# A change to a kernel

A Trainium2 kernel in Tile for eight cores. Each change is traced through the code before it is run; then its result is given, and at the end why.

## The inputs

From the reference program:

~~~python
D_MODEL = 1024
BATCH = 1
SEQ = 1024
DEPTH = 2
GRID_W = 64
CTX_LEN = 256
N_MIXERS = 4
MIX_CONV = 0
MIX_POOL = 1
MIX_MLA = 2
MIX_CHUNK = 3
BRANCH = D_MODEL
EPS = 1e-6
CONV_WIDTH = 31
POOL_WINDOWS = (2, 4, 8, 16)
POOL_GROUP = BRANCH // len(POOL_WINDOWS)
MLA_HEADS = D_MODEL // 128
MLA_NOPE = 128
MLA_ROPE = 64
MLA_V = 128
MLA_Q_RANK = 3 * D_MODEL // 8
MLA_KV_RANK = D_MODEL // 4
MLA_KVC = MLA_KV_RANK + MLA_ROPE
MLA_SCALE = (MLA_NOPE + MLA_ROPE) ** -0.5
ROPE_THETA = 10000.0
Q_BLOCK = 128
CHUNK = 128
CHUNK_GROUPS = 8
CHUNK_GC = BRANCH // CHUNK_GROUPS
kernel_name = 'hybrid_interleaved_diffusion_block'
_drawn_inputs = setup_float32
def setup_float32(seed: int = 0) -> dict:
    key = jax.random.key(0)
    ks = iter(jax.random.split(key, 40))
    def nrm(shape, s):
        return jax.random.normal(next(ks), shape, jnp.float32) * s
    nA, nB, nC, nD = (_n_layers_of(k) for k in range(N_MIXERS))
    D, E = D_MODEL, BRANCH
    HQK = MLA_HEADS * (MLA_NOPE + MLA_ROPE)
    HKV = MLA_HEADS * (MLA_NOPE + MLA_V)
    HV = MLA_HEADS * MLA_V
    return {
        'x': nrm((BATCH, SEQ, D), 1.0),
        'c': nrm((BATCH, D), 1.0),
        'ctx': nrm((BATCH, CTX_LEN, D), 1.0),
        'c_ctx': nrm((D,), 1.0),
        'norm_g': 1.0 + nrm((DEPTH, D), 0.05),
        'w_mod': nrm((DEPTH, D, 3 * D), 0.5 * D ** -0.5),
        'b_mod': nrm((DEPTH, 3 * D), 0.01),
        'cv_w_in': nrm((nA, D, 3 * E), D ** -0.5),
        'cv_dw': nrm((nA, CONV_WIDTH, E), CONV_WIDTH ** -0.5),
        'cv_db': nrm((nA, E), 0.01),
        'cv_ln_g': 1.0 + nrm((nA, E), 0.05),
        'cv_ln_b': nrm((nA, E), 0.01),
        'cv_w_out': nrm((nA, E, D), E ** -0.5),
        'pl_w_in': nrm((nB, D, 2 * E), D ** -0.5),
        'pl_w_grp': nrm((nB, len(POOL_WINDOWS), POOL_GROUP, POOL_GROUP), POOL_GROUP ** -0.5),
        'pl_scale': 1.0 + nrm((nB, E), 0.05),
        'pl_w_out': nrm((nB, E, D), E ** -0.5),
        'ml_w_in': nrm((nC, D, MLA_KVC + MLA_Q_RANK + HV), D ** -0.5),
        'ml_q_norm': 1.0 + nrm((nC, MLA_Q_RANK), 0.05),
        'ml_kv_norm': 1.0 + nrm((nC, MLA_KV_RANK), 0.05),
        'ml_w_uq': nrm((nC, MLA_Q_RANK, HQK), MLA_Q_RANK ** -0.5),
        'ml_w_ukv': nrm((nC, MLA_KV_RANK, HKV), MLA_KV_RANK ** -0.5),
        'ml_nope_norm': 1.0 + nrm((nC, 2, MLA_NOPE), 0.05),
        'ml_rope_norm': 1.0 + nrm((nC, 2, MLA_ROPE), 0.05),
        'ml_w_out': nrm((nC, HV, D), HV ** -0.5),
        'ch_w_in': nrm((nD, D, 3 * E), D ** -0.5),
        'ch_ln_g': 1.0 + nrm((nD, E), 0.05),
        'ch_ln_b': nrm((nD, E), 0.01),
        'ch_w_s': nrm((nD, CHUNK_GROUPS, CHUNK, CHUNK), CHUNK ** -0.5),
        'ch_b_s': 1.0 + nrm((nD, CHUNK, CHUNK_GROUPS), 0.05),
        'ch_w_out': nrm((nD, E, D), E ** -0.5),
    }
def setup_float32(seed=0):
    import zlib
    import numpy as np
    out = dict(_drawn_inputs(seed))
    spreads = {}
    factors = {'norm_g': 3.738,
     'b_mod': 6.801,
     'cv_db': 8.0,
     'cv_ln_g': 8.0,
     'cv_ln_b': 33.185,
     'pl_scale': 6.262}
    for name, (base, spread) in spreads.items():
        noise = np.random.default_rng([zlib.crc32(name.encode()), seed]).standard_normal(out[name].shape)
        drawn = base * np.exp(spread * noise) if base else spread * noise
        out[name] = jnp.asarray(drawn.astype(out[name].dtype))
    for name, factor in factors.items():
        out[name] = (out[name] * factor).astype(out[name].dtype)
    return out
def setup_inputs():
    return {k: jnp.asarray(v).astype(jnp.bfloat16) for k, v in setup_float32(0).items()}
~~~

## The kernel

This version passes the check below.

~~~python
import numpy as np
import ml_dtypes
import concourse.bass as bass
from concourse import mybir
from concourse.libnrt import PhysicalAddress, get_dma_mask_from_physical, logical_to_physical_core_id
BF = mybir.dt.bfloat16
F32 = mybir.dt.float32
ACT = mybir.ActivationFunctionType
ALU = mybir.AluOpType
AX = ("core_a", "core_b", "hbm")
EPS = 1e-6
P = 128
H = 144
def input_shard_spec():
    return {
        "x": (None, AX, None),
        "w_mod": (None, None, AX),
        "b_mod": (None, AX),
        "cv_dw": (None, None, AX),
        "cv_db": (None, AX),
    }
def _consts():
    bf = ml_dtypes.bfloat16
    cm = np.zeros((P, 256), np.float32)
    cm[:, :P] = np.eye(P)
    cm[np.arange(P), P + np.arange(P) % 32] = 1
    L = 1024
    tab = np.zeros((8, P, 544), np.float32)
    for core in range(8):
        t = core * P + np.arange(P)
        for g in range(4):
            h = 1 << g
            tab[core, :, g * P:(g + 1) * P] = 1.0 / (np.minimum(t + h, L) - np.maximum(t - h, 0))
        for w in range(2):
            i = core * P - 8 + 16 * w + np.arange(P)
            tab[core, :, 512 + w] = (i >= 0) & (i < L)
        for i in range(8):
            if core > 0:
                tab[core, (core - 1) * 16 + 8 + i, 514 + i] = 1
            if core < 7:
                tab[core, (core + 1) * 16 + i, 522 + i] = 1
    return cm.astype(bf), tab.reshape(8 * P, 544).astype(bf)
def kernel(tc, ins, outs):
    nc = tc.nc
    out = outs[0]
    cm_np, tab_np = _consts()
    cm_d = nc.inline_tensor(cm_np, name="cmask")
    tab_d = nc.inline_tensor(tab_np, name="ctab")
    G8 = [list(range(8))]
    V, S, T, PL = nc.vector, nc.scalar, nc.tensor, nc.gpsimd
    dma = nc.sync.dma_start
    dma2 = nc.scalar.dma_start
    pools = [tc.tile_pool(name="sb", bufs=1), tc.tile_pool(name="ps", bufs=8, space=bass.MemoryType.PSUM)]
    sb, pp = [p.__enter__() for p in pools]
    def st(shape, dt=BF, name=None, tag=None):
        return sb.tile(shape, dt, name=name, tag=tag or name)
    def ps(dt=F32, name="psb"):
        return pp.tile([P, 512 if dt == F32 else 1024], dt, name=name, tag="ps")
    def after(a, b, sync=False):
        cls = mybir.DependencyClass.Sync if sync else mybir.DependencyClass.NoSync
        tc.add_manual_dep(a.ins, b.ins.name, mybir.DependencyInfo(cls, mybir.DependencyReason.DATA), reason="order")
        return a
    vrc = st([8, P], BF, "vrc")
    vra = st([22, P], BF, "vra")
    cm = st([P, 256], BF, "cm")
    xo = st([P, 1024], BF, "xo")
    wm = [st([P, 8, 384], BF, f"wm{i}") for i in range(2)]
    wmr = [ins["w_mod"][i].rearrange("(k p) n -> p k n", p=P) for i in range(2)]
    dma(out=xo[:], in_=ins["x"][0])
    dma2(out=cm[:], in_=cm_d[:, :])
    dma(out=wm[0][:], in_=wmr[0])
    dma(out=vrc[:], in_=ins["c"][0].rearrange("(k p) -> k p", p=P))
    ident = cm[:, 0:P]
    mask = cm[:, P:P + 32]
    ones = st([P, P], BF, "ones")
    V.memset(ones[:], 1.0)
    onesf = st([P, P], F32, "onesf")
    PL.memset(onesf[:], 1.0)
    nhalf = st([P, 2], F32, "nhalf")
    V.memset(nhalf[:], -0.5)
    warm = st([P, 1], BF, "warm")
    S.activation(warm[:], ones[:, 0:1], ACT.Silu)
    dma(out=vra[0:16, :], in_=ins["norm_g"][:, :].rearrange("a (k p) -> (a k) p", p=P))
    dma(out=vra[16:22, :], in_=ins["b_mod"][:, :].rearrange("a (m p) -> (a m) p", p=P))
    xe = st([16, 1024], BF, "xe")
    pid = nc.sync.partition_id()
    w0 = st([P, 8, 3, P], BF, "w0")
    wi = ins["cv_w_in"][0].rearrange("(k p) n -> p k n", p=P)
    def load_w0(j):
        return dma(out=w0[:, :, j, :], in_=wi[:, :, bass.ds(pid * P + j * 1024, P)])
    load_w0(1)
    dma(out=xe[0:8, :], in_=ins["x"][0, 0:8, :])
    dma(out=xe[8:16, :], in_=ins["x"][0, 120:128, :])
    vrb = st([32, P], BF, "vrb")
    PL.memset(vrb[:], 0.0)
    dwr = st([31, P], BF, "dwr")
    dma(out=dwr[:], in_=ins["cv_dw"][0])
    dma(out=vrb[0:8, :], in_=ins["cv_ln_g"][0].rearrange("(k p) -> k p", p=P))
    dma(out=vrb[8:16, :], in_=ins["cv_ln_b"][0].rearrange("(k p) -> k p", p=P))
    dma(out=vrb[24:25, :], in_=ins["cv_db"][:, :])
    marks = st([P, 16], BF, "marks")
    nmark = [0]
    def mark():
        n = nmark[0]
        nmark[0] += 1
        return after(PL.memset(marks[0:1, n:n + 1], 0.0), cc.last_trigger)
    xg = [st([P, 8, 2, P], BF, f"xg{i}") for i in range(4)]
    modg = [st([P, 8, 3], F32, f"modg{i}") for i in range(2)]
    edg = st([P, 1024], BF, "edg")
    sgr = st([P, 8, H], BF, "sgr")
    yrx = st([P, 8, H + 4], BF, "yrx")
    V.memset(yrx[:], 1.0)
    yr = yrx[:, :, 2:H + 2]
    shared = xg + modg + [edg, sgr, yrx]
    ctx = tc.collective(replica_groups=G8, shared_outs=[t[:] for t in shared], sems=len(shared) + 4)
    cc = ctx.__enter__()
    sem = {id(t): s for t, s in zip(shared, cc.sems)}
    fsem = cc.sems[len(shared):]
    def gather(dst, src, pat):
        inc = cc.remote_dma_broadcast_einops(dst[:], src, remote_sem=sem[id(dst)], repeat=pat)
        cc.wait_inc(sem[id(dst)], inc, acquire=[dst[:]])
        return mark()
    def a2a(dst, src_tile):
        src = src_tile[:]
        src = bass.AP(src.tensor, src.offset, [list(src.ap[0]), [P, 8], [1, H]])
        view = dst[:, :, 2:H + 2] if dst is yrx else dst[:]
        inc = cc.remote_dma_broadcast_einops(view, src, remote_sem=sem[id(dst)],
                                             rearrange="R p S f -> S p R f")
        cc.wait_inc(sem[id(dst)], inc, acquire=[dst[:]])
        return mark()
    def spin(n, src, dep=None, w=512):
        pj = ps(F32, "pj")
        for _ in range(n):
            r = T.matmul(pj[:, 0:w], ident, src, start=True, stop=True)
            if dep is not None:
                after(r, dep)
        return r
    ss2 = st([P, 2], F32, "ss2")
    ssx = st([P, 1], F32, "ssx")
    junk = st([P, 512], BF, "junk")
    junk2 = st([P, 512], BF, "junk2")
    S.activation(junk[:], xo[:, 0:512], ACT.Square, scale=1.0 / 32, accum_out=ss2[:, 0:1])
    V.scalar_tensor_tensor(junk2[:], xo[:, 512:1024], 1.0 / 1024, xo[:, 512:1024], ALU.mult, ALU.mult, accum_out=ss2[:, 1:2])
    rx = st([P, 1], F32, "rx")
    rxo = V.scalar_tensor_tensor(rx[:], ss2[:, 0:1], EPS, ss2[:, 1:2], ALU.add, ALU.add)
    PL.tensor_tensor(rx[:], rx[:], nhalf[:, 0:1], ALU.pow)
    xh = st([P, 1024], BF, "xh")
    xs = st([P, 8, P], BF, "xs")
    xT = st([P, 8, H], BF, "xT")
    tpx = ps(BF, "tpx")
    pch = [None]
    def pc(r):
        if pch[0] is not None:
            after(r, pch[0])
        pch[0] = r
        return r
    def warmup(n, w):
        pj = ps(F32, "pj")
        for _ in range(n):
            pc(T.matmul(pj[:, 0:w], ident, xo[:, 0:w], start=True, stop=True))
    for k in range(8):
        t = T.transpose(tpx[:, k * P:(k + 1) * P], xo[:, k * P:(k + 1) * P], ident)
        if k == 0:
            after(t, rxo, True)
        pc(t)
    warmup(1, 256)
    def prep_x(i):
        c = slice(256 * i, 256 * i + 256)
        V.tensor_scalar(xh[:, c], xo[:, c], rx[:], None, ALU.mult)
        tp = ps(BF, "tp")
        for j in range(2):
            pc(T.transpose(tp[:, j * P:(j + 1) * P], xh[:, (2 * i + j) * P:(2 * i + j + 1) * P], ident))
        return tp
    def send_x(i, tp, dep=None):
        r = (S.copy if i == 1 else V.tensor_copy)(xs[:, 2 * i:2 * i + 2, :].rearrange("p k f -> p (k f)"), tp[:, 0:256])
        if dep is not None:
            after(r, dep, True)
        return gather(xg[i], xs[:, 2 * i:2 * i + 2, :], "R p k f -> S p R k f")
    cp0 = send_x(0, prep_x(0))
    warmup(1, 256)
    tv = ps(BF, "tv")
    pc(T.transpose(tv[:, 0:8], vrc[:, :], ident[0:8, 0:8]))
    vecc = st([P, 8], F32, "vecc")
    V.tensor_copy(vecc[:], tv[:, 0:8])
    tva = ps(BF, "tva")
    pc(T.transpose(tva[:, 0:22], vra[:, :], ident[0:22, 0:22]))
    sc_ = st([P, 8], BF, "silc")
    vec = st([P, 22], F32, "vec")
    V.tensor_copy(vec[:], tva[:, 0:22])
    silc = S.activation(sc_[:], vecc[:], ACT.Silu)
    after(S.copy(xT[:, :, 8:136], tpx[:, :].rearrange("p (k f) -> p k f", k=8)), silc)
    tp1 = prep_x(1)
    tp2 = prep_x(2)
    mods = [st([P, 3], F32, f"mods{i}") for i in range(2)]
    def mod(i, w, dep=None, vdep=None):
        pm = ps(F32, "pm")
        for m in range(3):
            for k in range(8):
                r = T.matmul(pm[:, 32 * m:32 * m + w], wm[i][:, k, m * P:(m + 1) * P], sc_[:, k:k + 1].broadcast_to([P, w]),
                             start=k == 0, stop=k == 7, skip_group_check=True)
                if dep is not None:
                    after(r, dep)
                else:
                    pc(r)
                    if m == 1 and k == 7:
                        pmm1 = r
        m = V.tensor_tensor(mods[i][:], pm[:, 0:96:32], vec[:, 16 + 3 * i:19 + 3 * i], ALU.add)
        if vdep is not None:
            after(m, vdep)
        gather(modg[i], mods[i][:], "R p m -> S p R m")
        return (r if dep is not None else pmm1), m
    def mod_vec(i, dep=None):
        A = st([P, 8], F32, f"A{i}")
        mg = modg[i][:].rearrange("p r m -> p (r m)")
        a = V.scalar_tensor_tensor(A[:], mg[:, 8:16], 1.0, vec[:, 8 * i:8 + 8 * i], ALU.add, ALU.mult)
        if dep is not None:
            after(a, dep)
        return A, mg[:, 0:8], mg[:, 16:24]
    pmm, modv = mod(0, 24)
    A0, sh0, gt0 = mod_vec(0)
    after(load_w0(0), pmm, True)
    tp3 = prep_x(3)
    send_x(1, tp1, modv)
    send_x(2, tp2, modv)
    cp3 = send_x(3, tp3, modv)
    gather(edg, xe[:], "R p f -> S (R p) f")
    after(load_w0(2), cp3, True)
    warmup(1, 512)
    pdw = ps(F32, "pdw")
    for p in range(4):
        for j in range(4):
            pc(T.matmul(pdw[32 * p:32 * p + 32, 8 * j:8 * j + 8], dwr[:, 32 * j:32 * j + 32], ident[0:31, p:32:4],
                        start=True, stop=True, tile_position=(0, 32 * p), skip_group_check=True))
    warmup(4, 512)
    lasttp = pch[0]
    after(dma(out=wm[1][:], in_=wmr[1]), cp3, True)
    tab = st([P, 544], BF, "tab")
    after(dma(out=tab[:], in_=tab_d[bass.ds(pid * P, P), :]), cp3, True)
    sel = tab[:, 514:530]
    wo0 = st([P, 8, 1024], BF, "wo0")
    wo1 = st([P, 8, 1024], BF, "wo1")
    wpl = st([P, 8, 2048], BF, "wpl")
    wgrp = st([P, 4, 2, 256], BF, "wgrp")
    plsb = st([P, 1024], BF, "plsb")
    wo0r = ins["cv_w_out"][0].rearrange("(k p) n -> p k n", p=P)
    wo1r = ins["pl_w_out"][0].rearrange("(k p) n -> p k n", p=P)
    wplr = ins["pl_w_in"][0].rearrange("(k p) n -> p k n", p=P)
    for hh in range(2):
        s4 = slice(4 * hh, 4 * hh + 4)
        after(dma(out=wo0[:, s4, :], in_=wo0r[:, s4, :]), cp3, True)
    after(dma(out=wpl[:, 0:2, 0:1024], in_=wplr[:, 0:2, 0:1024]), cp3, True)
    sh0b = st([P, 8], BF, "sh0b")
    V.tensor_copy(sh0b[:], sh0)
    w0s = st([P, 3, 8, P], BF, "w0s")
    def scale_w0(j, k0=0, k1=8, dep=None):
        for k in range(k0, k1):
            w = V.tensor_scalar(w0s[:, j, k, :], w0[:, k, j, :], A0[:, k:k + 1], None, ALU.mult)
            if j == 2:
                after(w, dep or bacp)
        return w
    bias0 = st([P, 3], F32, "bias0")
    scale_w0(1)
    lasts0 = scale_w0(0)
    onw = st([P, 512], BF, "onw")
    PL.memset(onw[:], 1.0)
    pin = [[ps(F32, "pin") for _ in range(2)] for _ in range(2)]
    def inproj(acc, j, h, i, last=True):
        r = None
        for kk in range(2):
            k = 2 * i + kk
            r = T.matmul(acc[:, :], w0s[:, j, k, :], xg[i][:, 4 * h:4 * h + 4, kk, :], start=k == 0, stop=last and k == 7)
        return r
    def inproj_h(h, i):
        inproj(pin[h][1], 1, h, i)
        r = inproj(pin[h][0], 0, h, i, False)
        if i == 3:
            r = T.matmul(pin[h][0][:, :], dba[:], onw[:], start=False, stop=True)
        return r
    pb0 = ps(F32, "pb0")
    def bias_mm(n, j, dep):
        for k in range(8):
            m = T.matmul(pb0[:, n:n + 1], w0[:, k, j, :], sh0b[:, k:k + 1], start=k == 0, stop=k == 7, skip_group_check=True)
            after(m, dep)
        return m
    for h in range(2):
        r = after(inproj(pin[h][1], 1, h, 0), lasttp)
    tvb = ps(BF, "tvb")
    after(T.transpose(tvb[:, 0:32], vrb[:, :], ident[0:32, 0:32]), r)
    pinb = bias_mm(0, 1, r)
    for h in range(2):
        pin0 = inproj(pin[h][0], 0, h, 0, False)
    pin1 = bias_mm(2, 0, pin0)
    for i in (1, 2):
        for h in range(2):
            inproj_h(h, i)
    V.tensor_scalar(bias0[:, 0:1], pb0[:, 0:1], 0.5, None, ALU.mult)
    V.tensor_copy(bias0[:, 2:3], pb0[:, 2:3])
    dba = st([P, P], BF, "dba")
    bacp = V.tensor_scalar(dba[:], ident, bias0[:, 2:3], None, ALU.mult)
    vecb = st([P, 32], F32, "vecb")
    V.tensor_copy(vecb[:], tvb[:, 0:32])
    lng, lnb, db = vecb[:, 0:8], vecb[:, 8:16], vecb[:, 24:25]
    dwt = st([P, 4, 8], BF, "dwt")
    S.copy(dwt[:].rearrange("p j q -> p (j q)"), pdw[:, 0:32])
    w4 = st([P, 4, 8, 32], BF, "w4")
    for j in range(4):
        after(V.tensor_tensor(w4[:, j], dwt[:, j, :].unsqueeze(2).broadcast_to([P, 8, 32]),
                              mask.unsqueeze(1).broadcast_to([P, 8, 32]), ALU.mult), lasts0)
    scale_w0(2, 0, 4)
    inproj_h(0, 3)
    lastb1 = inproj(pin[1][1], 1, 1, 3)
    YW = 1024 + 32
    y4 = st([P, 4, YW], BF, "y4")
    PL.memset(y4[:, :, 0:16], 0.0)
    PL.memset(y4[:, :, 1024:YW], 0.0)
    th = st([P, 1024], BF, "th")
    ygp = st([P, 4 + 1024 + 8], BF, "ygp")
    PL.memset(ygp[:, 0:4], 0.0)
    PL.memset(ygp[:, 1028:1036], 0.0)
    sgp = st([P, 1024 + 16], BF, "sgp")
    ycp = st([P, 1024 + 16], BF, "ycp")
    for t in (sgp, ycp):
        PL.memset(t[:, 0:8], 0.0)
        PL.memset(t[:, 1032:1040], 0.0)
    def glu(h):
        sl = slice(512 * h, 512 * h + 512)
        a = S.activation(th[:, sl], pin[h][1][:, :], ACT.Tanh, scale=0.5, bias=bias0[:, 0:1])
        d = V.scalar_tensor_tensor(ygp[:, 4 + 512 * h:516 + 512 * h], th[:, sl], 1.0, pin[h][0][:, :], ALU.add, ALU.mult)
        return a, d
    def rep_mm(acc, j, n0, off, n):
        for p in range(4):
            rows = slice(0, P) if n < 512 else slice(32 * j, 32 * j + 32)
            m = T.matmul(acc[32 * p:32 * p + 32, n0:n0 + n], ident[rows, 32 * j:32 * j + 32], ygp[rows, off + p:off + p + n],
                         start=True, stop=True, tile_position=(rows.start, 32 * p), skip_group_check=True)
            after(m, order[0])
        return m
    pgc = {}
    def gmm(h, ks, dep):
        if h not in pgc:
            pgc[h] = ps(F32, "pgc")
        for k in ks:
            m = T.matmul(pgc[h][:, :], w0s[:, 2, k, :], xg[k // 2][:, 4 * h:4 * h + 4, k % 2, :], start=k == 0, stop=k == 7)
            after(m, dep)
        return m
    def gact(h):
        return after(S.activation(sgp[:, 8 + 512 * h:520 + 512 * h], pgc[h][:, :], ACT.Silu, bias=bias0[:, 1:2]), lastcp)
    def evict(h, pys, plan, adep, vdep):
        for j in range(4):
            dst = y4[:, j, 12 + 512 * h:524 + 512 * h]
            if plan[j] == "A":
                adep = after(S.copy(dst, pys[j][:, :]), adep)
            else:
                vdep = after(V.tensor_copy(dst, pys[j][:, :]), vdep)
        return adep, vdep
    order = [gmm(0, range(2), lastb1)]
    _, lastd = glu(0)
    pys = [ps(F32, "py") for _ in range(4)]
    for j in range(4):
        lastrep = rep_mm(pys[j], j, 0, 1, 512)
    for kk in range(2):
        after(T.matmul(pin[1][0][:, :], w0s[:, 0, 6 + kk, :], xg[3][:, 4:8, kk, :], start=False, stop=False), lastrep)
    lastab = after(T.matmul(pin[1][0][:, :], dba[:], onw[:], start=False, stop=True), lastrep)
    bias_mm(1, 2, lastab)
    lasta, d1 = glu(1)
    lastcp, lastd = evict(0, pys, "AAAV", lasta, lastd)
    after(d1, lastd)
    order[0] = gmm(0, range(2, 3), lastab)
    order[0], _ = mod(1, 1, order[0], d1)
    pys = [ps(F32, "py") for _ in range(4)]
    for j in range(4):
        lastrep = rep_mm(pys[j], j, 0, 513, 512)
    lastcp, lastd = evict(1, pys, "VAVA", lastcp, d1)
    order[0] = lastrep
    for c0, cn in ((0, 480), (480, 272), (752, 272)):
        pc = ps(F32, "pc")
        for q in range(8):
            for j in range(4):
                lastc = T.matmul(pc[32 * j:32 * j + 32, 0:cn], w4[:, j, q, :], y4[:, j, c0 + 4 * q:c0 + 4 * q + cn],
                                 start=q == 0, stop=q == 7, tile_position=(0, 32 * j))
                after(lastc, order[0])
        if c0 == 0:
            py = ps(F32, "py")
            order[0] = lastc
            for j in range(4):
                order[0] = rep_mm(py, j, 4 * j, 1025, 4)
            lastd = after(V.tensor_copy(y4[:, :, 1036:1040], py[:, 0:16].rearrange("p (j c) -> p j c", j=4)), lastd)
            lastd = after(V.tensor_copy(bias0[:, 1:2], pb0[:, 1:2]), lastd)
            scale_w0(2, 4, 8, lastd)
        if c0 == 480:
            yev = V.tensor_scalar(ycp[:, 8 + c0:8 + c0 + cn], pc[:, 0:cn], 0.5, db, ALU.mult, ALU.add)
        else:
            S.activation(ycp[:, 8 + c0:8 + c0 + cn], pc[:, 0:cn], ACT.Identity, scale=0.5, bias=db)
    evm = a2a(yrx, ycp)
    gmm(0, range(3, 8), lastc)
    gact(0)
    g1m = gmm(1, range(4), lastc)
    gt1 = modg[1][:].rearrange("p r m -> p (r m)")[:, 16:24]
    dgt = st([P, 8, P], BF, "dgt")
    after(V.tensor_tensor(dgt[:], ident.unsqueeze(1).broadcast_to([P, 8, P]), gt1.unsqueeze(2).broadcast_to([P, 8, P]), ALU.mult), yev)
    gtb = st([P, 1024], BF, "gtb")
    idA, idB = ident, cm[:, 112:128]
    def gram(pq, src, k):
        a, b = src[:, k, 0:P], src[:, k, 16:H]
        T.matmul(pq[:, 0:P], a, a, start=k == 0, stop=k == 7, skip_group_check=True)
        return T.matmul(pq[:, P:H], b, src[:, k, P:H], start=False, stop=k == 7, skip_group_check=True)
    ids = st([P, P], BF, "ids")
    after(V.tensor_scalar(ids[:], ident, 1.0 / 1024, None, ALU.mult), lasts0)
    def diag_of(pq, dst, add):
        V.scalar_tensor_tensor(junk[:, P:H], pq[:, P:H], 1024 * add, ids[:, 112:128], ALU.add, ALU.mult, accum_out=dst[:, 1:2])
        V.scalar_tensor_tensor(junk[:, 0:P], pq[:, 0:P], 1024 * add, ids[:], ALU.add, ALU.mult, accum_out=dst[:, 0:1])
    val = st([P, 2], F32, "val")
    after(V.tensor_copy(val[:], tab[:, 512:514]), yev)
    drsb = []
    def spread(col, dt, name, dep=None, vdep=None, adep=None):
        d = st([P, H], dt, name)
        v = V.tensor_scalar(d[:, 0:P], idA, col[:, 0:1], None, ALU.mult)
        if vdep is not None:
            after(v, vdep)
        if adep is None:
            PL.tensor_scalar(d[:, P:H], idB, col[:, 1:2], None, ALU.mult)
        else:
            drsb.append(after(S.activation(d[:, P:H], idB, ACT.Copy, scale=col[:, 1:2]), adep))
        pb = ps(F32, "pb")
        r = T.matmul(pb[:, 0:H], (ones if dt == BF else onesf)[:], d[:], start=True, stop=True)
        if dep is not None:
            after(r, dep)
        return pb[:, 0:H], r
    pgr = ps(F32, "pgr")
    for r in range(8):
        m = T.matmul(pgr[:, 0:P + 1], yrx[:, r, 2:P + 2], yrx[:, r, 1:P + 2], start=r == 0, stop=r == 7, skip_group_check=True)
        after(m, g1m)
        lastgr = T.matmul(pgr[:, P + 1:H + 2], yrx[:, r, 18:H + 2], yrx[:, r, P + 2:H + 3], start=False, stop=r == 7,
                          skip_group_check=True)
    gmm(1, range(4, 8), lastgr)
    g1a = gact(1)
    mu = st([P, 2], F32, "mu")
    m2 = st([P, 2], F32, "m2")
    rs = st([P, 2], F32, "rs")
    V.tensor_scalar(mu[:], pgr[:, 0:H + 2:H + 1], 1.0 / 1024, None, ALU.mult)
    V.scalar_tensor_tensor(m2[:], mu[:], 1.0, mu[:], ALU.mult, ALU.mult)
    diag_of(pgr[:, 1:H + 1], rs, EPS)
    for w in range(2):
        eps = V.tensor_scalar(rs[:, w:w + 1], rs[:, w:w + 1], m2[:, w:w + 1], EPS, ALU.subtract, ALU.max)
    rsp = PL.tensor_tensor(rs[:], rs[:], nhalf[:], ALU.pow)
    evg = a2a(sgr, sgp)
    after(cc.last_trigger, rsp)
    gtcs = []
    pmu, pbm = spread(mu, BF, "dmu", None, eps)
    mub = st([P, H], BF, "mub")
    mubc = V.tensor_copy(mub[:], pmu)
    for h in range(2):
        pgt = ps(F32, "pgt")
        after(T.matmul(pgt[:, :], ones[:], dgt[:, 4 * h:4 * h + 4, :], start=True, stop=True), pbm)
        gtc = S.copy(gtb[:, 512 * h:512 * h + 512], pgt[:, :])
        gtcs.append(gtc)
    u = st([P, 8, H], BF, "u")
    def u_sub(q, E):
        s2 = slice(2 * q, 2 * q + 2)
        return E.tensor_tensor(u[:, s2], yr[:, s2], mub[:].unsqueeze(1).broadcast_to([P, 2, H]), ALU.subtract)
    prs, pbr = spread(rs, BF, "drs", None, mubc, g1a)
    u_sub(0, V)
    u_sub(1, V)
    after(u_sub(2, PL), evg)
    after(u_sub(3, PL), evg)
    for g in gtcs:
        after(g, drsb[0])
    rsb = st([P, H], BF, "rsb")
    rsc = V.tensor_copy(rsb[:], prs)
    ph = ps(F32, "ph")
    for k in range(8):
        m = T.matmul(ph[:, 16 * k:16 * k + 16], edg[:, k * P:(k + 1) * P], sel, start=True, stop=True)
        after(m, pbr)
    spin(4, w0s[:, 0, 0:4, :], pbr)
    z = st([P, 8, H], BF, "z")
    po = [ps(F32, "po") for _ in range(3)]
    def reg(banks, d, w):
        return banks[d // 3][:, (d % 3) * w:(d % 3 + 1) * w]
    vchain = [rsc]
    achain = [gtcs[-1]]
    def vc(x):
        vchain[0] = after(x, vchain[0])
        return x
    def ac(x):
        achain[0] = after(x, achain[0])
    def z_mult(q):
        s2 = slice(2 * q, 2 * q + 2)
        if q == 0:
            for k in range(2):
                vc(V.tensor_tensor(u[:, k, :], u[:, k, :], rsb[:], ALU.mult))
        else:
            vc(V.tensor_tensor(u[:, s2], u[:, s2], rsb[:].unsqueeze(1).broadcast_to([P, 2, H]), ALU.mult))
        if q % 2:
            for k in (2 * q, 2 * q + 1):
                vc(V.tensor_scalar(u[:, k, :], u[:, k, :], lng[:, k:k + 1], lnb[:, k:k + 1], ALU.mult, ALU.add))
            ac(S.activation(z[:, s2], u[:, s2], ACT.Silu))
        else:
            for k in (2 * q, 2 * q + 1):
                ac(S.activation(z[:, k, :], u[:, k, :], ACT.Silu, scale=lng[:, k:k + 1], bias=lnb[:, k:k + 1]))
    def z_gate(k0, k1):
        zl = V.tensor_tensor(z[:, k0:k1], z[:, k0:k1], sgr[:, k0:k1], ALU.mult)
        vc(zl)
        kd = [(k, d) for k in range(k0, k1) for d in range(8)]
        if k1 == 8:
            kd = [(k, d) for ds in ((0, 1, 2), (3, 4, 5), (6, 7)) for k in (6, 7) for d in ds]
        for k, d in kd:
            if 1:
                T.matmul(reg(po, d, H), wo0[:, k, d * P:(d + 1) * P], z[:, k, :], start=k == 0 and d % 3 == 0, stop=k == 7,
                         skip_group_check=True)
        return zl
    z_mult(0)
    z_mult(1)
    z_gate(0, 1)
    z_gate(1, 2)
    z_mult(2)
    z_gate(2, 4)
    z_mult(3)
    z_gate(4, 6)
    zl = z_gate(6, 8)
    A1, sh1, _ = mod_vec(1, zl)
    x1a = st([P, 8, H], BF, "x1a")
    x1n = st([P, 8, P + 4], BF, "x1n")
    after(V.tensor_copy(x1n[:, :, P:P + 1], sh1.unsqueeze(2)), zl)
    ph3 = ph[:, 0:P].rearrange("p (k f) -> p k f", k=8)
    after(V.tensor_copy(xT[:, :, 0:8], ph3[:, :, 0:8]), zl)
    xtc = after(V.tensor_copy(xT[:, :, 136:144], ph3[:, :, 8:16]), zl)
    after(dma(out=wgrp[:], in_=ins["pl_w_grp"][0].rearrange("g (c p) n -> p g c n", p=P)), evm, True)
    after(dma(out=plsb[:], in_=ins["pl_scale"][:, :].broadcast_to([P, 1024])), evm, True)
    for hh, k0, k1, dep in ((0, 2, 3, evm), (0, 3, 4, evg), (0, 4, 8, evg), (1, 0, 4, evg), (1, 4, 8, evg)):
        after(dma(out=wpl[:, k0:k1, 1024 * hh:1024 * hh + 1024], in_=wplr[:, k0:k1, 1024 * hh:1024 * hh + 1024]), dep, True)
    after(dma(out=wo1[:, 4:8, :], in_=wo1r[:, 4:8, :]), evg, True)
    for hh in range(2):
        c5 = slice(512 * hh, 512 * hh + 512)
        after(dma(out=wo1[:, 0:4, c5], in_=wo1r[:, 0:4, c5]), evg, True)
    for g in range(4):
        after(V.tensor_tensor(wgrp[:, g], wgrp[:, g], plsb[:, 256 * g:256 * g + 256].unsqueeze(1).broadcast_to([P, 2, 256]),
                              ALU.mult), xtc)
    x1t = st([P, 8, H], BF, "x1t")
    GW = P + 1
    pv = {g: ps(F32, "pv") for g in (1, 3, 2, 0)}
    pr = ps(F32, "pr")
    def v_mm(g, ks):
        for k in ks:
            for n in range(2):
                c = 2 * g + n
                m = T.matmul(pv[g][:, n * H:(n + 1) * H], wpl[:, k, c * P:(c + 1) * P], x1a[:, k, :],
                             start=k == 0 and n == 0, stop=k == 7, skip_group_check=True)
        return m
    for d in range(8):
        V.scalar_tensor_tensor(x1t[:, d, :], reg(po, d, H), gt0[:, d:d + 1], xT[:, d, :], ALU.mult, ALU.add)
        S.activation(x1a[:, d, :], x1t[:, d, :], ACT.Copy, scale=A1[:, d:d + 1])
        gram(pr, x1t, d)
        if d >= 5:
            for g in (1, 3, 2, 0):
                v_mm(g, (d - 5,))
    for g in (1, 3, 2, 0):
        v_mm(g, (3,))
    x1r = st([P, 1024], BF, "x1r")
    r1 = st([P, 2], F32, "r1")
    diag_of(pr, r1, EPS)
    V.tensor_scalar(r1[:, 1:2], r1[:, 1:2], EPS, None, ALU.max)
    PL.tensor_tensor(r1[:], r1[:], nhalf[:], ALU.pow)
    dr1 = st([P, H], BF, "dr1")
    V.tensor_scalar(dr1[:, 0:P], idA, r1[:, 0:1], val[:, 0:1], ALU.mult, ALU.mult)
    V.tensor_scalar(dr1[:, P:H], idB, r1[:, 1:2], val[:, 1:2], ALU.mult, ALU.mult)
    v_mm(1, range(4, 8))
    lastv = v_mm(3, range(4, 8))
    pb1 = ps(F32, "pb1")
    after(T.matmul(pb1[:, 0:H], ones[:], dr1[:], start=True, stop=True), lastv)
    r1b = st([P, H], BF, "r1b")
    V.tensor_copy(r1b[:], pb1[:, 0:H])
    for g in (2, 0):
        v_mm(g, range(4, 8))
    bias1 = st([P, 8], F32, "bias1")
    sg1 = st([P, 8, P], BF, "sg1")
    vt = st([P, 8, H], BF, "vt")
    vr = st([P, 8, H], BF, "vr")
    s_a = st([P, 8, H], BF, "s_a")
    s_b = st([P, 8, H], BF, "s_b")
    pd = st([P, 8, P], BF, "pd")
    def v_evict(g):
        t2 = slice(2 * g, 2 * g + 2)
        S.copy(vr[:, t2], pv[g][:, 0:2 * H].rearrange("p (n f) -> p n f", n=2))
        V.tensor_tensor(vt[:, t2], vr[:, t2],
                        r1b[:].unsqueeze(1).broadcast_to([P, 2, H]), ALU.mult)
    def pooled(g):
        t2 = slice(2 * g, 2 * g + 2)
        E = PL if g == 1 else V
        cur, lo, hi, sh = vt, 0, H, 1
        nxt = s_a
        for lev in range(g + 1):
            a = 1 if lev == 0 else sh // 2
            b = 0 if lev == 0 else sh // 2
            lo2, hi2 = lo + a, hi - b
            E.tensor_tensor(nxt[:, t2, lo2:hi2], cur[:, t2, lo2 - a:hi2 - a], cur[:, t2, lo2 + b:hi2 + b], ALU.add)
            cur, nxt = nxt, (s_b if nxt is s_a else s_a)
            lo, hi, sh = lo2, hi2, sh * 2
        E.tensor_tensor(nxt[:, t2, 8:136], cur[:, t2, 8:136],
                        tab[:, g * P:(g + 1) * P].unsqueeze(1).broadcast_to([P, 2, P]), ALU.mult)
        E.tensor_tensor(pd[:, t2], nxt[:, t2, 8:136], vt[:, t2, 8:136], ALU.subtract)
    for hh in range(4):
        s2 = slice(2 * hh, 2 * hh + 2)
        V.tensor_tensor(x1n[:, s2, 0:P], x1a[:, s2, 8:136], r1b[:, 8:136].unsqueeze(1).broadcast_to([P, 2, P]), ALU.mult)
    v_evict(1)
    pooled(1)
    def gate_mm(pq, g, n, dep=None):
        c = 2 * g + n
        for k in range(8):
            r = T.matmul(pq[:, n * GW:(n + 1) * GW], wpl[:, k, 1024 + c * P:1024 + (c + 1) * P], x1n[:, k, 0:GW],
                         start=k == 0, stop=k == 7, skip_group_check=True)
            if dep is not None:
                after(r, dep)
        return r
    def gate_act(pq, g, n0=0, n1=2):
        pq3 = pq[:, 0:2 * GW].rearrange("p (n f) -> p n f", n=2)
        S.copy(bias1[:, 2 * g + n0:2 * g + n1].unsqueeze(2), pq3[:, n0:n1, P:P + 1])
        for n in range(n0, n1):
            c = 2 * g + n
            S.activation(sg1[:, c, :], pq3[:, n, 0:P], ACT.Silu, bias=bias1[:, c:c + 1])
    for g in (3, 2, 1):
        pq = ps(F32, "pq")
        for n in range(2):
            lastq = gate_mm(pq, g, n)
        gate_act(pq, g)
    pq = ps(F32, "pq")
    lastq = gate_mm(pq, 0, 0, lastq)
    pqx = ps(F32, "pq")
    gate_act(pq, 0, 0, 1)
    v_evict(3)
    pooled(3)
    v_evict(2)
    v_evict(0)
    pooled(2)
    pooled(0)
    y1 = st([P, 8, P], BF, "y1")
    def grp(g, dep):
        pw = ps(F32, "pw")
        for n in range(2):
            for c in range(2):
                r = T.matmul(pw[:, n * P:(n + 1) * P], wgrp[:, g, c, n * P:(n + 1) * P], pd[:, 2 * g + c, :],
                             start=c == 0, stop=c == 1, skip_group_check=True)
                after(r, dep)
        for a, b in ((0, 1), (1, 2)) if g == 0 else ((0, 2),):
            t2 = slice(2 * g + a, 2 * g + b)
            V.tensor_tensor(y1[:, t2], pw[:, P * a:P * b].rearrange("p (n f) -> p n f", n=b - a), sg1[:, t2], ALU.mult)
        return r
    lastq = grp(2, grp(3, lastq))
    lastq = gate_mm(pqx, 0, 1, lastq)
    gate_act(pqx, 0, 1, 2)
    lastq = grp(0, grp(1, lastq))
    fs = st([P, 1024], BF, "fs")
    og = st([P, 1024], BF, "og")
    groups = ((0, 1), (2, 3), (4, 5), (6, 7))
    pf = [ps(F32, "pf") for _ in range(4)]
    KA, KB = (6, 7, 4, 5), (2, 3, 0, 1)
    prev = [lastq]
    def out_mm(q, ks):
        c = slice(256 * q, 256 * q + 256)
        ptr = ps(BF, "ptr")
        for d in (2 * q, 2 * q + 1):
            prev[0] = after(T.transpose(ptr[:, (d % 2) * P:(d % 2 + 1) * P], x1t[:, d, 8:136], ident), prev[0])
        S.copy(x1r[:, c], ptr[:, 0:256])
        for k in ks:
            r = T.matmul(pf[q][:, 0:256], y1[:, k, :], wo1[:, k, c], start=k == 6, stop=k == 1)
            if prev[0] is not None:
                after(r, prev[0])
            prev[0] = r
        if 1 in ks:
            o = V.tensor_tensor(og[:, c], pf[q][:, 0:256], gtb[:, c], ALU.mult)
            if lastf:
                after(o, lastf[-1])
            lastf.append(V.tensor_tensor(fs[:, c], og[:, c], x1r[:, c], ALU.add))
    lastf = []
    out_mm(0, KA + KB)
    out_mm(1, KA + KB)
    out_mm(2, KA + KB)
    out_mm(3, KA + KB)
    orow = out[0].rearrange("(r p) n -> p r n", p=P)
    def slot(q, r0, r1):
        ds = groups[q]
        return xg[min(q, 3)][:, r0:r1, ds[0] % 2:ds[0] % 2 + len(ds)].rearrange("p r k f -> p r (k f)")
    for arm in tc.SwitchCoreId([mybir.EngineType.Pool, mybir.EngineType.SP]):
        me = arm.logical % 8
        base = arm.logical - me
        def phys(r):
            return logical_to_physical_core_id(base + r, arm.node_id_4, trn_type="TRN2")
        masks = [get_dma_mask_from_physical(phys(r), phys(0)) for r in range(8)]
        pa = PhysicalAddress.from_phys(phys(0), node_id=arm.node_id_4)
        for q, ds in enumerate(groups):
            c = slice(P * ds[0], P * (ds[-1] + 1))
            if me:
                cc.remote_dma(slot(q, me, me + 1)[:, 0], fs[:, c], remote_sem=fsem[q],
                              pid=pa.pnc, routing_id=pa.rid, dma_engine_mask=masks[me])
            else:
                cc.wait_inc(fsem[q], sum(bin(m).count("1") for m in masks[1:]), acquire=[slot(q, 0, 8)])
        if not me:
            def own(c):
                dma(out=out[0, 0:P, c], in_=fs[:, c])
            def others(q):
                ds = groups[q]
                dma(out=orow[:, 1:8, P * ds[0]:P * (ds[-1] + 1)], in_=slot(q, 1, 8))
            own(slice(0, 512))
            others(0)
            others(1)
            own(slice(512, 1024))
            others(2)
            others(3)
    ctx.__exit__(None, None, None)
    for p in reversed(pools):
        p.__exit__(None, None, None)
~~~

## The check

Each version is built for the chip and then run in the instruction-level simulator with its race detector on. The run must end, and the outputs must be finite and agree with the reference within bounds. A version can fail by a data race, a semaphore race, a deadlock, NaN or inf, wrong values, a read of memory that it has not written, or a refusal by the build. The simulator fills memory that was never written with NaN and refuses most reads of bytes that still belong to an earlier tile. Tile gives a tile its slot at its first write; tiles of one tag take their slots in the order in which the code first writes them, while other ready work may be reordered; a deadlock over slots is found when the kernel is built.

## Change 1, to the kernel above

~~~diff
--- before.py
+++ after.py
@@ -98,6 +98,7 @@
     dma(out=vrb[0:8, :], in_=ins["cv_ln_g"][0].rearrange("(k p) -> k p", p=P))
     dma(out=vrb[8:16, :], in_=ins["cv_ln_b"][0].rearrange("(k p) -> k p", p=P))
     dma(out=vrb[24:25, :], in_=ins["cv_db"][:, :])
+    dma(out=vrb[16:24, :], in_=ins["pl_scale"][0].rearrange("(k p) -> k p", p=P))
     marks = st([P, 16], BF, "marks")
     nmark = [0]
     def mark():
@@ -241,28 +242,22 @@
     wo1 = st([P, 8, 1024], BF, "wo1")
     wpl = st([P, 8, 2048], BF, "wpl")
     wgrp = st([P, 4, 2, 256], BF, "wgrp")
-    plsb = st([P, 1024], BF, "plsb")
     wo0r = ins["cv_w_out"][0].rearrange("(k p) n -> p k n", p=P)
     wo1r = ins["pl_w_out"][0].rearrange("(k p) n -> p k n", p=P)
     wplr = ins["pl_w_in"][0].rearrange("(k p) n -> p k n", p=P)
-    for hh in range(2):
-        s4 = slice(4 * hh, 4 * hh + 4)
-        after(dma(out=wo0[:, s4, :], in_=wo0r[:, s4, :]), cp3, True)
-    after(dma(out=wpl[:, 0:2, 0:1024], in_=wplr[:, 0:2, 0:1024]), cp3, True)
+    for k0, k1 in ((0, 4), (4, 6)):
+        after(dma(out=wo0[:, k0:k1, :], in_=wo0r[:, k0:k1, :]), cp3, True)
+    after(dma(out=wpl[:, 0:1, 0:1024], in_=wplr[:, 0:1, 0:1024]), cp3, True)
     sh0b = st([P, 8], BF, "sh0b")
     V.tensor_copy(sh0b[:], sh0)
     w0s = st([P, 3, 8, P], BF, "w0s")
-    def scale_w0(j, k0=0, k1=8, dep=None):
+    def scale_w0(j, k0=0, k1=8):
         for k in range(k0, k1):
-            w = V.tensor_scalar(w0s[:, j, k, :], w0[:, k, j, :], A0[:, k:k + 1], None, ALU.mult)
-            if j == 2:
-                after(w, dep or bacp)
+            w = (PL if j == 2 else V).tensor_scalar(w0s[:, j, k, :], w0[:, k, j, :], A0[:, k:k + 1], None, ALU.mult)
         return w
     bias0 = st([P, 3], F32, "bias0")
     scale_w0(1)
     lasts0 = scale_w0(0)
-    onw = st([P, 512], BF, "onw")
-    PL.memset(onw[:], 1.0)
     pin = [[ps(F32, "pin") for _ in range(2)] for _ in range(2)]
     def inproj(acc, j, h, i, last=True):
         r = None
@@ -272,10 +267,7 @@
         return r
     def inproj_h(h, i):
         inproj(pin[h][1], 1, h, i)
-        r = inproj(pin[h][0], 0, h, i, False)
-        if i == 3:
-            r = T.matmul(pin[h][0][:, :], dba[:], onw[:], start=False, stop=True)
-        return r
+        return inproj(pin[h][0], 0, h, i)
     pb0 = ps(F32, "pb0")
     def bias_mm(n, j, dep):
         for k in range(8):
@@ -290,25 +282,23 @@
     for h in range(2):
         pin0 = inproj(pin[h][0], 0, h, 0, False)
     pin1 = bias_mm(2, 0, pin0)
-    for i in (1, 2):
-        for h in range(2):
-            inproj_h(h, i)
+    for h in range(2):
+        inproj_h(h, 1)
+    inproj_h(0, 2)
+    lasta0 = inproj_h(0, 3)
+    for i in (2, 3):
+        lastb1 = after(inproj(pin[1][1], 1, 1, i), lasta0)
     V.tensor_scalar(bias0[:, 0:1], pb0[:, 0:1], 0.5, None, ALU.mult)
     V.tensor_copy(bias0[:, 2:3], pb0[:, 2:3])
-    dba = st([P, P], BF, "dba")
-    bacp = V.tensor_scalar(dba[:], ident, bias0[:, 2:3], None, ALU.mult)
     vecb = st([P, 32], F32, "vecb")
     V.tensor_copy(vecb[:], tvb[:, 0:32])
-    lng, lnb, db = vecb[:, 0:8], vecb[:, 8:16], vecb[:, 24:25]
+    lng, lnb, pls, db = vecb[:, 0:8], vecb[:, 8:16], vecb[:, 16:24], vecb[:, 24:25]
     dwt = st([P, 4, 8], BF, "dwt")
     S.copy(dwt[:].rearrange("p j q -> p (j q)"), pdw[:, 0:32])
     w4 = st([P, 4, 8, 32], BF, "w4")
     for j in range(4):
         after(V.tensor_tensor(w4[:, j], dwt[:, j, :].unsqueeze(2).broadcast_to([P, 8, 32]),
                               mask.unsqueeze(1).broadcast_to([P, 8, 32]), ALU.mult), lasts0)
-    scale_w0(2, 0, 4)
-    inproj_h(0, 3)
-    lastb1 = inproj(pin[1][1], 1, 1, 3)
     YW = 1024 + 32
     y4 = st([P, 4, YW], BF, "y4")
     PL.memset(y4[:, :, 0:16], 0.0)
@@ -322,11 +312,17 @@
     for t in (sgp, ycp):
         PL.memset(t[:, 0:8], 0.0)
         PL.memset(t[:, 1032:1040], 0.0)
-    def glu(h):
+    scale_w0(2)
+    def glu_t(h):
         sl = slice(512 * h, 512 * h + 512)
-        a = S.activation(th[:, sl], pin[h][1][:, :], ACT.Tanh, scale=0.5, bias=bias0[:, 0:1])
-        d = V.scalar_tensor_tensor(ygp[:, 4 + 512 * h:516 + 512 * h], th[:, sl], 1.0, pin[h][0][:, :], ALU.add, ALU.mult)
-        return a, d
+        return S.activation(th[:, sl], pin[h][1][:, :], ACT.Tanh, scale=0.5, bias=bias0[:, 0:1])
+    def glu_d(h, dep=None):
+        sl = slice(512 * h, 512 * h + 512)
+        t = V.tensor_scalar(th[:, sl], th[:, sl], 1.0, None, ALU.add)
+        if dep is not None:
+            after(t, dep)
+        return after(V.scalar_tensor_tensor(ygp[:, 4 + 512 * h:516 + 512 * h], pin[h][0][:, :], bias0[:, 2:3], th[:, sl],
+                                            ALU.add, ALU.mult), t)
     def rep_mm(acc, j, n0, off, n):
         for p in range(4):
             rows = slice(0, P) if n < 512 else slice(32 * j, 32 * j + 32)
@@ -352,25 +348,20 @@
             else:
                 vdep = after(V.tensor_copy(dst, pys[j][:, :]), vdep)
         return adep, vdep
-    order = [gmm(0, range(2), lastb1)]
-    _, lastd = glu(0)
+    order = [lastb1]
+    glu_t(0)
+    lastd = glu_d(0)
     pys = [ps(F32, "py") for _ in range(4)]
     for j in range(4):
         lastrep = rep_mm(pys[j], j, 0, 1, 512)
-    for kk in range(2):
-        after(T.matmul(pin[1][0][:, :], w0s[:, 0, 6 + kk, :], xg[3][:, 4:8, kk, :], start=False, stop=False), lastrep)
-    lastab = after(T.matmul(pin[1][0][:, :], dba[:], onw[:], start=False, stop=True), lastrep)
+    for i in (2, 3):
+        lastab = after(inproj(pin[1][0], 0, 1, i), lastrep)
     bias_mm(1, 2, lastab)
-    lasta, d1 = glu(1)
-    lastcp, lastd = evict(0, pys, "AAAV", lasta, lastd)
-    after(d1, lastd)
-    order[0] = gmm(0, range(2, 3), lastab)
-    order[0], _ = mod(1, 1, order[0], d1)
-    pys = [ps(F32, "py") for _ in range(4)]
-    for j in range(4):
-        lastrep = rep_mm(pys[j], j, 0, 513, 512)
-    lastcp, lastd = evict(1, pys, "VAVA", lastcp, d1)
-    order[0] = lastrep
+    lasta = glu_t(1)
+    lastcp, lastd = evict(0, pys, "AVAV", lasta, lastd)
+    d1 = glu_d(1, lastd)
+    order[0], _ = mod(1, 1, lastab, d1)
+    order[0] = gmm(0, range(1), order[0])
     for c0, cn in ((0, 480), (480, 272), (752, 272)):
         pc = ps(F32, "pc")
         for q in range(8):
@@ -378,22 +369,29 @@
                 lastc = T.matmul(pc[32 * j:32 * j + 32, 0:cn], w4[:, j, q, :], y4[:, j, c0 + 4 * q:c0 + 4 * q + cn],
                                  start=q == 0, stop=q == 7, tile_position=(0, 32 * j))
                 after(lastc, order[0])
+            if c0 == 0 and q == 2:
+                order[0] = lastc
+                pys = [ps(F32, "py") for _ in range(4)]
+                for j in range(4):
+                    lastrep = rep_mm(pys[j], j, 0, 513, 512)
+                lastcp, lastd = evict(1, pys, "VAVA", lastcp, d1)
+                order[0] = lastrep
         if c0 == 0:
             py = ps(F32, "py")
-            order[0] = lastc
+            order[0] = gmm(0, range(1, 2), lastc)
             for j in range(4):
                 order[0] = rep_mm(py, j, 4 * j, 1025, 4)
             lastd = after(V.tensor_copy(y4[:, :, 1036:1040], py[:, 0:16].rearrange("p (j c) -> p j c", j=4)), lastd)
             lastd = after(V.tensor_copy(bias0[:, 1:2], pb0[:, 1:2]), lastd)
-            scale_w0(2, 4, 8, lastd)
         if c0 == 480:
             yev = V.tensor_scalar(ycp[:, 8 + c0:8 + c0 + cn], pc[:, 0:cn], 0.5, db, ALU.mult, ALU.add)
         else:
             S.activation(ycp[:, 8 + c0:8 + c0 + cn], pc[:, 0:cn], ACT.Identity, scale=0.5, bias=db)
     evm = a2a(yrx, ycp)
-    gmm(0, range(3, 8), lastc)
+    after(dma(out=wo0[:, 6:8, :], in_=wo0r[:, 6:8, :]), evm, True)
+    gmm(0, range(2, 8), lastc)
     gact(0)
-    g1m = gmm(1, range(4), lastc)
+    g1m = gmm(1, range(3), lastc)
     gt1 = modg[1][:].rearrange("p r m -> p (r m)")[:, 16:24]
     dgt = st([P, 8, P], BF, "dgt")
     after(V.tensor_tensor(dgt[:], ident.unsqueeze(1).broadcast_to([P, 8, P]), gt1.unsqueeze(2).broadcast_to([P, 8, P]), ALU.mult), yev)
@@ -431,8 +429,7 @@
         after(m, g1m)
         lastgr = T.matmul(pgr[:, P + 1:H + 2], yrx[:, r, 18:H + 2], yrx[:, r, P + 2:H + 3], start=False, stop=r == 7,
                           skip_group_check=True)
-    gmm(1, range(4, 8), lastgr)
-    g1a = gact(1)
+    g1m = gmm(1, range(3, 8), lastgr)
     mu = st([P, 2], F32, "mu")
     m2 = st([P, 2], F32, "m2")
     rs = st([P, 2], F32, "rs")
@@ -442,8 +439,6 @@
     for w in range(2):
         eps = V.tensor_scalar(rs[:, w:w + 1], rs[:, w:w + 1], m2[:, w:w + 1], EPS, ALU.subtract, ALU.max)
     rsp = PL.tensor_tensor(rs[:], rs[:], nhalf[:], ALU.pow)
-    evg = a2a(sgr, sgp)
-    after(cc.last_trigger, rsp)
     gtcs = []
     pmu, pbm = spread(mu, BF, "dmu", None, eps)
     mub = st([P, H], BF, "mub")
@@ -451,19 +446,19 @@
     for h in range(2):
         pgt = ps(F32, "pgt")
         after(T.matmul(pgt[:, :], ones[:], dgt[:, 4 * h:4 * h + 4, :], start=True, stop=True), pbm)
-        gtc = S.copy(gtb[:, 512 * h:512 * h + 512], pgt[:, :])
-        gtcs.append(gtc)
+        gtcs.append(pgt)
     u = st([P, 8, H], BF, "u")
     def u_sub(q, E):
         s2 = slice(2 * q, 2 * q + 2)
         return E.tensor_tensor(u[:, s2], yr[:, s2], mub[:].unsqueeze(1).broadcast_to([P, 2, H]), ALU.subtract)
-    prs, pbr = spread(rs, BF, "drs", None, mubc, g1a)
+    prs, pbr = spread(rs, BF, "drs", None, mubc, yev)
+    g1a = after(gact(1), drsb[0])
+    evg = a2a(sgr, sgp)
+    after(cc.last_trigger, rsp)
     u_sub(0, V)
     u_sub(1, V)
     after(u_sub(2, PL), evg)
     after(u_sub(3, PL), evg)
-    for g in gtcs:
-        after(g, drsb[0])
     rsb = st([P, H], BF, "rsb")
     rsc = V.tensor_copy(rsb[:], prs)
     ph = ps(F32, "ph")
@@ -476,7 +471,7 @@
     def reg(banks, d, w):
         return banks[d // 3][:, (d % 3) * w:(d % 3 + 1) * w]
     vchain = [rsc]
-    achain = [gtcs[-1]]
+    achain = [g1a]
     def vc(x):
         vchain[0] = after(x, vchain[0])
         return x
@@ -516,6 +511,8 @@
     z_mult(3)
     z_gate(4, 6)
     zl = z_gate(6, 8)
+    for h in range(2):
+        ac(S.copy(gtb[:, 512 * h:512 * h + 512], gtcs[h][:, :]))
     A1, sh1, _ = mod_vec(1, zl)
     x1a = st([P, 8, H], BF, "x1a")
     x1n = st([P, 8, P + 4], BF, "x1n")
@@ -524,16 +521,12 @@
     after(V.tensor_copy(xT[:, :, 0:8], ph3[:, :, 0:8]), zl)
     xtc = after(V.tensor_copy(xT[:, :, 136:144], ph3[:, :, 8:16]), zl)
     after(dma(out=wgrp[:], in_=ins["pl_w_grp"][0].rearrange("g (c p) n -> p g c n", p=P)), evm, True)
-    after(dma(out=plsb[:], in_=ins["pl_scale"][:, :].broadcast_to([P, 1024])), evm, True)
-    for hh, k0, k1, dep in ((0, 2, 3, evm), (0, 3, 4, evg), (0, 4, 8, evg), (1, 0, 4, evg), (1, 4, 8, evg)):
+    for hh, k0, k1, dep in ((0, 1, 2, evm), (0, 2, 4, evg), (0, 4, 8, evg), (1, 0, 4, evg), (1, 4, 8, evg)):
         after(dma(out=wpl[:, k0:k1, 1024 * hh:1024 * hh + 1024], in_=wplr[:, k0:k1, 1024 * hh:1024 * hh + 1024]), dep, True)
     after(dma(out=wo1[:, 4:8, :], in_=wo1r[:, 4:8, :]), evg, True)
     for hh in range(2):
         c5 = slice(512 * hh, 512 * hh + 512)
         after(dma(out=wo1[:, 0:4, c5], in_=wo1r[:, 0:4, c5]), evg, True)
-    for g in range(4):
-        after(V.tensor_tensor(wgrp[:, g], wgrp[:, g], plsb[:, 256 * g:256 * g + 256].unsqueeze(1).broadcast_to([P, 2, 256]),
-                              ALU.mult), xtc)
     x1t = st([P, 8, H], BF, "x1t")
     GW = P + 1
     pv = {g: ps(F32, "pv") for g in (1, 3, 2, 0)}
@@ -639,9 +632,9 @@
                 r = T.matmul(pw[:, n * P:(n + 1) * P], wgrp[:, g, c, n * P:(n + 1) * P], pd[:, 2 * g + c, :],
                              start=c == 0, stop=c == 1, skip_group_check=True)
                 after(r, dep)
-        for a, b in ((0, 1), (1, 2)) if g == 0 else ((0, 2),):
-            t2 = slice(2 * g + a, 2 * g + b)
-            V.tensor_tensor(y1[:, t2], pw[:, P * a:P * b].rearrange("p (n f) -> p n f", n=b - a), sg1[:, t2], ALU.mult)
+        for n in range(2):
+            c = 2 * g + n
+            V.scalar_tensor_tensor(y1[:, c, :], pw[:, n * P:(n + 1) * P], pls[:, c:c + 1], sg1[:, c, :], ALU.mult, ALU.mult)
         return r
     lastq = grp(2, grp(3, lastq))
     lastq = gate_mm(pqx, 0, 1, lastq)
~~~

### Trace

1. The hunks in order.
 - `vrb[16:24, :]` now receives `pl_scale`.
 - `plsb` goes. `wo0` loads rows 0:4 and 4:6 early, and `wpl` loads only row 0 early.
 - `scale_w0(2)` moves to GpSimd without manual edges, and `onw` goes.
 - `inproj_h` loses the `dba` matmul. The projection order becomes pin[0] complete, then pin[1][1].
 - `dba` goes and `pls` appears.
 - `glu` splits into `glu_t` and `glu_d`.
 - The main sequence is reordered, with the second replication placed inside the first convolution at q == 2.
 - `gmm` ranges change, and `wo0[:, 6:8]` loads after `evm`.
 - `gact(1)` and `a2a(sgr, sgp)` move after `spread(rs)`.
 - The `gtb` copies move after the z stage, so two `pgt` banks live longer.
 - The `wpl` pieces are resplit, and the `wgrp` scaling goes.
 - `grp` multiplies by `pls`.

2. `vrb`. `PL.memset(vrb[:], 0.0)` comes first, then four DMAs fill rows 0:8, 8:16, 24:25 and 16:24, all disjoint. `pl_scale[0]` has 1024 elements, which gives [8, 128]. Row 16+c becomes `vecb[:, 16+c]` through the [32, 128] transpose and `V.tensor_copy(vecb[:], tvb[:, 0:32])`. `pl_scale` is not in `input_shard_spec`, so all 1024 values are present. This closes.

3. Is the pool scale still the same product? The old code multiplied column 256g+m of the group weight. The new one multiplies `pw[:, n*P:(n+1)*P]`, whose partition p is output channel 256g+128n+p, by `pls[:, c:c+1]` with c = 2g+n. Channel c*128+p is the same index. For g=0, n=0 this is c=0, and for g=3, n=1 it is c=7. The operands are one PSUM tensor, one SBUF tensor and an fp32 pointer scalar. The Trainium skill's PSUM page allows at most one tensor input from PSUM on VectorE, and that holds. The output is bf16 in SBUF.

4. Weight pieces. `wo0` has 0:4, 4:6, then 6:8 before `z_gate(6, 8)` in the code. `wpl` first half has 0:1, 1:2, 2:4, 4:8, and the second half has 0:4 and 4:8. All are complete before their readers in program order. No reader of `plsb`, `onw`, `dba` or `bacp` remains: `dep or bacp` went with the `scale_w0` signature, and both `dba[:]` matmuls are deleted.

5. `scale_w0(2)` on GpSimd reads `w0`, `A0` and writes `w0s`, all in SBUF, so the ban on PSUM for that engine is kept. It follows `load_w0(2)` and precedes the first `gmm` in code. Could GpSimd block a trigger that its own input needs? Its input DMA waits for `cp3`, the mark of the fourth x gather, which needs no `w0s`. There is no loop.

6. Accumulation groups.
 - pin[0][0]: i=0 with `last=False`, then i=1, 2, 3 with stop at k=7.
 - pin[0][1]: i=0, 1, 2, 3.
 - pin[1][1]: i=0, 1, then `for i in (2, 3)`.
 - pin[1][0]: i=0, 1, then `for i in (2, 3)` after `lastrep`.
 - Each has k = 0..7 once, with start only at k=0, and each owns its bank.
 - `gmm(0)`: 0; 1; 2..7. `gmm(1)`: 0..2; 3..7. Both complete before `gact`.
 - `pb0` holds several column groups. Each is finished before the next start clears bits, and clearing bits keeps data, per the Trainium skill's PSUM page.

7. Does the new GLU give the same value? Before, `(th + 1) * (pin + bias)` with the bias added by `dba` times ones. Now `th` becomes th+1 in place, then `(pin + bias0[:, 2:3]) * th`. `bias0[:, 2:3]` is copied from `pb0[:, 2:3]` earlier in code. The in-place `tensor_scalar` has identical input and output ranges, so there is no partial overlap. th+1 lies in [0, 2] and its extra bf16 rounding is about 2^-9 relative, below what the bf16 `ygp` already costs. The factor 0.5 still sits in the `ycp` eviction. This closes.

8. Does the convolution read `y4` before it is written? For c0=0 and q=0..2 the last column read is 4*2+480 = 488. `evict(0)` fills 12:524 and the memset fills 0:16. From q=3 to q=7 the end is 508, still under 524. At c0=480 the end is 780, and `evict(1)` gives 524:1036. At c0=752 the end is 1052, with 1036:1040 from `py` and 1040:1056 zero from the memset, where `y4[:, :, 1036:1040]` is written after that memset. `rep_mm(…, 513, 512)` reads `ygp` up to 1028, and `glu_d(1)` comes before it in code. All written.

9. PSUM slots, first half (eight).
 - Before the first `pys`: four pin, `pb0`, `tvb`, `pdw`. The last two are released by their copies and pin[0] by GLU 0, which `rep_mm` needs anyway.
 - With `pys` x4: pin[1] x2 + `pb0` + 4 = 7, and `pm` makes 8.
 - `pgc[0]` needs one release. `evict(0)` depends only on the replication and `lasta`/`lastd`, and pin[1] goes by `glu_t(1)`/`glu_d(1)`, whose matmuls precede `pm`.
 - At q == 2: `pb0`, `pm`, `pgc[0]`, `pc`, `pys` x4 = 8. `pm` is released by `mods`, ordered after `d1`, and `d1` waits for `glu_t(1)`, `evict(0)` and `lastab`.
 - `py` and the next `pc` need one slot each, which `pm` or the second `pys` can give. `evict(1)` follows `lastcp` and `d1`, neither later than it. No cycle.

10. The q == 2 insertion changes `order[0]` to `lastc`, then `lastrep`. The later convolution matmuls come after `lastrep`, and the replication after the q=2 matmuls. One direction only. The open `pc` group is in another bank than `pys`, so the replication's start flags do not touch its bits.

11. Slots, second half. `pgc[1]`, `pgr`, `pmu`, `pgt` x2, `prs` = 6 while `gact(1)` waits for `drsb[0]`, so the later `gact(1)` holds no needed slot. Then `pgt` x2, `prs`, `ph`, `pj`, `po` x3 = 8, with `pgc[1]` released by `gact(1)` and `pgr` by `diag_of`. `pr` takes the slot of `prs` (after `rsc`) or `pj`. `pv` x4 + `pr` + `po` x3 = 8, which needs both `pgt` and `ph` gone. Could the moved `gtb` copies wait on something behind `pv`? They follow `achain`, whose last element is the `z_mult(3)` activation, and they come before `x1a` in code. `ph` goes by the two `xT` copies. This closes.

12. ScalarE order: `drsb[0]` → `g1a` → z activations → `gtb` copies. `gact(1)` also follows `lastcp`, which is earlier. `drsb[0]` needs `rs`, from `pgr`, from the `ycp` exchange, which does not need `sgp`. The manual edge on `drsb[0]` now names `yev`, a VectorE instruction, with class NoSync. Does it leave a hazard? The true inputs `rs` and `cm` are tracked by access, and `yev` already lies upstream through `ycp`, `yrx` and `rs`, so correctness does not lean on this edge. Whether the builder objects to a cross-engine NoSync edge is not shown.

13. The exchange. `a2a(sgr, sgp)` still follows both `gact` calls in code. The trigger waits for `rsp`. `u_sub(2, PL)` and `u_sub(3, PL)` follow `evg`, and the GpSimd part of `spread(mu)` has no edge to `evg`. `wait_inc` counts are derived as before, one semaphore per destination.

14. Final writes into core 0's `xg`. Could a peer overwrite `xg` before core 0's last `gmm(1, range(3, 8))`? A peer's `fs` needs its `z`, which needs `sgr` from core 0, sent only after core 0's `gact(1)`. That consumes every `gmm` read, and the pin reads precede `ycp`. The order holds with the moved lines.

15. Weighing. No missing write, slot cycle or index error was found. The riskiest new access is the prolonged life of the two `pgt` banks, closed by `ac(S.copy(gtb…, gtcs[h]…))` standing before `pr` and `pv` are first written. The residual doubt is the cross-engine NoSync edge and slot timing under reordering. The forecast is a pass.

Verdict before the run: it passes the check (chance of passing: 86 in 100).

### Result

The version passed the check.

## Why change 1 passed

A near version read memory that it had not written, or went out of bounds:

~~~text
concourse.bass_interp.WorkerFailure: Worker process crashed during simulation: 1 (exit code 1), 2 (exit code 1), 3 (exit code 1), 4 (exit code 1), 5 (exit code 1), 6 (exit code 1), 7 (exit code 1), 8 (exit code 1)
Worker 1 raised RuntimeError: Attempt to read data for sbuf tensor wo0_282 (id: 44) accessed memory that's uninitialized
(The other workers' errors are in this exception's `raised`, and on stderr.)
~~~

From that version to this one:

~~~diff
--- before.py
+++ after.py
@@ -389,4 +389,5 @@
             S.activation(ycp[:, 8 + c0:8 + c0 + cn], pc[:, 0:cn], ACT.Identity, scale=0.5, bias=db)
     evm = a2a(yrx, ycp)
+    after(dma(out=wo0[:, 6:8, :], in_=wo0r[:, 6:8, :]), evm, True)
     gmm(0, range(2, 8), lastc)
     gact(0)
@@ -520,5 +521,4 @@
     after(V.tensor_copy(xT[:, :, 0:8], ph3[:, :, 0:8]), zl)
     xtc = after(V.tensor_copy(xT[:, :, 136:144], ph3[:, :, 8:16]), zl)
-    after(dma(out=wo0[:, 6:8, :], in_=wo0r[:, 6:8, :]), evm, True)
     after(dma(out=wgrp[:], in_=ins["pl_w_grp"][0].rearrange("g (c p) n -> p g c n", p=P)), evm, True)
     for hh, k0, k1, dep in ((0, 1, 2, evm), (0, 2, 4, evg), (0, 4, 8, evg), (1, 0, 4, evg), (1, 4, 8, evg)):
~~~

The split of the `wo0` load is where this change could most easily break. Early loads now cover only rows 0:4 and 4:6. `z_gate(6, 8)` multiplies with `wo0[:, k, d * P:(d + 1) * P]` for k = 6 and 7. Only `after(dma(out=wo0[:, 6:8, :], in_=wo0r[:, 6:8, :]), evm, True)` writes those rows.

The line stands directly after `evm = a2a(yrx, ycp)`, before the z stage, so the dependency tracker gives those matmuls a read-after-write edge to the load.

In the near version the same line stood after the `xT` copies, behind `zl = z_gate(6, 8)`. Tile follows accesses in code order, so the matmuls had no earlier writer to wait for, and the load became a later write over bytes already read. The message, an uninitialized read of `wo0_282`, names the tensor. That the readers are the k = 6 and 7 matmuls is likely, since no other reader uses unwritten rows. The `evm` edge only delays the load and never holds its readers.

The deciding rule, dependencies from access history in code order, is supported by the message and the moved line. The other risks also close: `pls` comes from rows loaded before the transpose, and the `gtb` copies, which release both `pgt` banks, stand in the code before the first writes of `pr` and `pv`.

On a chip. No chip run of this version is shown, and a pass in the simulator leaves that open.

The trace in hindsight. The forecast was right. Step 4 decided it: "then 6:8 before `z_gate(6, 8)` in the code", the very order the near version lacked.

Step 7 is false in "about 2^-9 relative, below what the bf16 `ygp` already costs". A bf16 rounding costs up to 2^-8 relative, and the extra rounding of th+1 has the same bound as that of `ygp`, so it is not below it. The values still agreed within the check.

Step 8 is off by one in "the last column read is 488": the slice ends at 488, so the last column read is 487, and the conclusion holds.

Step 11 asks too much in "which needs both `pgt` and `ph` gone". The first `v_mm` stands in the code after the d = 5 read of `po`, when `po[0]` and `po[1]` have had their last readers. Only `po[2]`, `pr` and four `pv` then need slots, six in all, so one of the three older banks has to be gone. The count was stricter than the code, and its conclusion holds.

The result settles the doubts of steps 12 and 15 for this build: the edge on `drsb[0]` from the VectorE instruction `yev` was accepted, and no slot deadlock was found. Step 12 left the builder's treatment of that edge open and did not rest on it.

To carry over. When a weight load is split or delayed in a Tile kernel, check for every piece that its DMA stands in the code before the first matmul that reads those rows; a manual edge that delays the DMA does not make the reader wait for it.
